# A change to a kernel

A Trainium2 kernel in raw Bass. Each change is traced through the code before it is run; then its result is given, and at the end why.

## The inputs

From the reference program:

~~~python
D_MODEL = 1024
BATCH = 1
SEQ = 256
DEPTH = 2
DEC_BATCH = 8
DEC_SEQ = 8
PAST_LEN = 2048
PAGE_SIZE = 128
GLA_HEADS = 4
GLA_DK = 64
GLA_DV = 128
GLA_RANK = 16
GLA_TAU = 16.0
GLA_CHUNK = 64
SB_HEADS = 4
SB_DIM = 64
SB_BLOCK = 128
SB_BIAS_INIT = -8.0
CONV_CH = 256
CONV_WIDTH = 31
D_FF = 2816
EPS = 1e-6
GLA_QK = GLA_HEADS * GLA_DK
GLA_V = GLA_HEADS * GLA_DV
SB_W = SB_HEADS * SB_DIM
MIX_WIDTH = GLA_V + SB_W + CONV_CH
IN_SIZES = (GLA_QK, GLA_QK, GLA_V, GLA_V, GLA_RANK, SB_W, SB_W, SB_W, 2 * CONV_CH)
IN_COLS = sum(IN_SIZES)
kernel_name = "hymba_gla_stickbreak_conformer_macaron_step"
_drawn_inputs = setup_inputs
def setup_inputs(seed: int = 0) -> dict:
    key = jax.random.key(seed)
    keys = jax.random.split(key, 32)
    f32 = jnp.float32
    nrm = lambda i, shape, scale: jax.random.normal(keys[i], shape, f32) * scale
    gain = lambda i, shape: 1.0 + 0.02 * jax.random.normal(keys[i], shape, f32)
    n_pages = PAST_LEN // PAGE_SIZE
    n_used = DEC_BATCH * n_pages
    n_pool = n_used + (n_used + 3) // 4
    page_table = jax.random.permutation(keys[4], n_pool)[:n_used].reshape(DEC_BATCH, n_pages).astype(jnp.int32)
    L, D, F = DEPTH, D_MODEL, D_FF
    return {
        'x_prompt': nrm(0, (BATCH, SEQ, D), 1.0),
        'x_sample': nrm(1, (DEC_BATCH, DEC_SEQ, D), 1.0),
        'cache_sb_k': nrm(2, (L, n_pool, PAGE_SIZE, SB_HEADS, SB_DIM), 1.0),
        'cache_sb_v': nrm(3, (L, n_pool, PAGE_SIZE, SB_HEADS, SB_DIM), 1.0),
        'page_table': page_table,
        'state_gla': nrm(5, (L, DEC_BATCH, GLA_HEADS, GLA_DK, GLA_DV), 1.0),
        'state_conv': nrm(6, (L, DEC_BATCH, CONV_WIDTH - 1, CONV_CH), 0.5),
        'ffn1_norm_pre': gain(7, (L, D)),
        'ffn1_norm_post': gain(8, (L, D)),
        'ffn1_w_gate': nrm(9, (L, D, F), D ** -0.5),
        'ffn1_w_up': nrm(10, (L, D, F), D ** -0.5),
        'ffn1_w_down': nrm(11, (L, F, D), F ** -0.5),
        'mix_norm_pre': gain(12, (L, D)),
        'mix_norm_post': gain(13, (L, D)),
        'w_in': nrm(14, (L, D, IN_COLS), D ** -0.5),
        'gla_w_a2': nrm(15, (L, GLA_RANK, GLA_QK), GLA_RANK ** -0.5),
        'gla_b_a': nrm(16, (L, GLA_QK), 0.1),
        'gla_norm': gain(17, (L, GLA_V)),
        'sb_bias': SB_BIAS_INIT + nrm(28, (L, SB_HEADS), 0.1),
        'conv_w': nrm(18, (L, CONV_WIDTH, CONV_CH), CONV_WIDTH ** -0.5),
        'conv_b': nrm(19, (L, CONV_CH), 0.02),
        'conv_norm_g': gain(20, (L, CONV_CH)),
        'conv_norm_b': nrm(21, (L, CONV_CH), 0.02),
        'w_out': nrm(22, (L, MIX_WIDTH, D), MIX_WIDTH ** -0.5),
        'ffn2_norm_pre': gain(23, (L, D)),
        'ffn2_norm_post': gain(24, (L, D)),
        'ffn2_w_gate': nrm(25, (L, D, F), D ** -0.5),
        'ffn2_w_up': nrm(26, (L, D, F), D ** -0.5),
        'ffn2_w_down': nrm(27, (L, F, D), F ** -0.5),
    }
def setup_inputs(seed=0):
    import zlib
    import numpy as np
    out = dict(_drawn_inputs(seed))
    spreads = {}
    factors = {'ffn1_norm_post': 2.881,
     'gla_norm': 14.361,
     'sb_bias': 8.0,
     'conv_norm_g': 16.857,
     'conv_norm_b': 16.859,
     'ffn2_norm_pre': 3.912,
     'ffn2_norm_post': 16.243,
     'mix_norm_post': 3.111}
    for name, (base, spread) in spreads.items():
        noise = np.random.default_rng([zlib.crc32(name.encode()), seed]).standard_normal(out[name].shape)
        drawn = base * np.exp(spread * noise) if base else spread * noise
        out[name] = __import__('jax').numpy.asarray(drawn.astype(out[name].dtype))
    for name, factor in factors.items():
        out[name] = (out[name] * factor).astype(out[name].dtype)
    return out
~~~

## The kernel

This version passes the check below. Parts that the changes do not touch are left out, as marked.

~~~python
from contextlib import ExitStack
import numpy as np
import concourse.bass as bass
from concourse import mybir
ALU = mybir.AluOpType
ACT = mybir.ActivationFunctionType
F32 = mybir.dt.float32
F32R = mybir.dt.float32r
U8 = mybir.dt.uint8
I32 = mybir.dt.int32
P = 128
D = 1024
# ... lines 13 to 16 left out
TP = 256
DB, DT = 8, 8
TS = DB * DT
T = TP + TS
NT = 3
G = 4
PAGES = 16
H = 4
# ... lines 25 to 32 left out
SLOTS = 8
LEAD = 6
# ... lines 35 to 40 stand in the diff
            + [("sv", c, 2064 + P * c) for c in range(2)] + [("gv", c, 512 + P * c) for c in range(4)]
            + [("gg", c, 1024 + P * c) for c in range(4)])
NIN = len(UNITS_IN)
# ... lines 44 to 46 left out
U_OUT = U_IN + NIN
# ... lines 48 to 58 left out
def constants():
    i = np.arange(P)
    parts, at, n = [], {}, 0
    def put(name, a):
# ... lines 63 to 65 left out
        at[name] = (n, n + a.shape[1])
        n += a.shape[1]
        parts.append(full)
    put("ident", np.eye(P))
    put("mean_d", np.full((P, P), 1.0 / D))
    put("mean_dv", np.full((P, P), 1.0 / DV))
    put("mean_ch", np.full((P, P), 1.0 / 256))
    put("ones", np.ones((P, P)))
    put("from_here", (i[:, None] >= i[None, :]).astype(np.float32))
    seg = np.ones(T)
    seg[[0, P]] = 0
    seg[TP::DT] = 0
    put("gla_keep", np.tile(seg, (P, 1)))
    put("causal", np.where(i[:, None] < i[None, :], 0, NEG))
    b, t = i[:TS] // DT, i[:TS] % DT
    qbatch, qhead, qt_ = i // 32, i // DT % H, i % DT
    mask = [np.where((b[None, :] == G * g + qbatch[:, None]) & (t[None, :] < qt_[:, None]), 0, NEG) for g in range(DB // G)]
    put("new_mask", np.concatenate(mask, 1))
# ... lines 84 to 95 stand in the diff
w_loaded0 w_loaded1 w_loaded2 w_loaded3 w_loaded4 w_loaded5 w_loaded6 w_loaded7 w_hi w_lo w_used act_step dve_step par_turned par_placed
par_ready sq_ready sx_done x_mean f7_ready gate_r gt_ready r_ready h_hi h_lo v_turned v_placed x_ready gate_act gate_up gu_hi gu_lo f_ready
fsq_ready ss_done post_mean zin_act zin_dve glu_ready cleared cst_turned cst_placed rs_placed sk_turned sk_placed
cso_turned cso_placed loga_pre loga_x loga_neg loga_l b_ready qk_d qk_e qk_ready qk_used att_done rect_done gates_ready khat_d khat_e khat_ready
knat_turned knat_ready knm_ready s1_prod st_prod s1_ready s2_ready st_done o_prod o_sq o_mean o_r o_read o_done
# ... lines 101 to 108 left out
def scored(l, it):
    return 2 * min(it + 1, TURNED[l]) + max(it + 1 - TURNED[l], 0)
# ... lines 111 to 119 stand in the diff
             wn_ready=1, wn_turned=1, wn_placed=1, sk_turned=1, sk_placed=2, cso_turned=1, cso_placed=2, v_turned=6, v_placed=18,
             kz_loaded=256 if TURNED[l] else 0, kp_loaded0=256 + 64 * max(TURNED[l] - 1, 0), kp_loaded1=256 + 64 * max(TURNED[l] - 1, 0),
             ks_loaded0=256 + keys_loaded(l, ITS, 0), ks_loaded1=256 + keys_loaded(l, ITS, 1),
             vs_loaded0=256, vs_loaded1=256, vp_loaded0=256, vp_loaded1=256,
# ... lines 124 to 133 stand in the diff
    return at("zin_act", m - 12) if m < 19 else at("zin_dve", m - 5)
def slots():
    slot = []
    for l in range(L):
# ... lines 138 to 140 left out
        slot += [attn + m if m < 4 else other + (m - 4) % 4 for m in range(NIN)]
# ... lines 142 to 160 left out
        self.eng, self.own, self.count, self.last = eng, own, {}, None
# ... lines 162 to 165 left out
        self.last = (sem, self.count[sem.name])
# ... lines 167 to 175 left out
def build(nc, ins, outs):
    stack = ExitStack()
    top = [nc.sbuf_base + 31 & ~31]
    def sb(name, shape, dt=F32, at=None):
        size = int(np.prod(shape[1:])) * (1 if dt == U8 else 4)
        size = size + 31 & ~31
        where = top[0] if at is None else at[0]
        if at is None:
            top[0] += size
        else:
# ... lines 186 to 192 stand in the diff
    w_l = sb("w_l", [P, SLOTS, 8, P], F32R, at=[raw_at])
    w_at = top[0]
# ... lines 195 to 207 left out
    rsT = sb("rsT", [P, NT])
# ... lines 209 to 236 left out
    gq = sb("gq", [P, 2, T], at=a)
    gk = sb("gk", [P, 2, T], at=a)
    gv = sb("gv", [P, NT, 512], at=a)
    knm = sb("knm", [TS, DB, 256], at=[a[0]])
# ... lines 241 to 243 left out
    qt = sb("qt", [P, 2, 2, T], at=a)
# ... lines 245 to 249 left out
    osq = sb("osq", [P, H, T], at=[a[0]])
    kt = sb("kt", [P, 2, 2, T], at=a)
    att = sb("att", [P, NT, H, P], at=a)
    s_at = [a[0]]
    s1 = sb("s1", [P, 2, DV], at=s_at)
    s2 = sb("s2", [P, 2, DV], at=s_at)
# ... lines 256 to 261 stand in the diff
    kx_ = sb("kx_", [P, 2, 8, P], at=k_at)
    assert k_at[0] <= nc.sbuf_usable_end
    kpz = sb("kpz", [P, 2, G, 2, 256], at=[a[0]])
    wT = sb("wT", [P, ITS, 4, P], at=[a[0]])
    yt = sb("yt", [P, NT, D], at=[a[0]])
# ... lines 267 to 275 left out
    kn = sb("kn", [P, NT, 256], at=a)
# ... lines 277 to 286 left out
    xn = nc.alloc_sbuf_tensor_at("xn", [P, NT, D], F32, offset=base)
    parn = nc.alloc_sbuf_tensor_at("parn", [NPAR, L, P], F32, offset=base + NT * D * 4)
# ... lines 289 to 293 left out
        return bank[n + (0 if i % 2 else 4)]
    def cst_(name, rows=P, cols=None):
# ... lines 296 to 302 stand in the diff
    def page_ids(eng, regs, it, batches):
        for i, b in enumerate(batches):
# ... lines 305 to 316 left out
    def halo(c):
        return dd[:, 1, c, 0:HALO + TP]
    def windows(c):
        first = halo(c)
        return bass.AP(first.tensor, first.offset, [first.ap[0], [DT, TP // DT], [1, EXT]])
# ... lines 322 to 328 left out
    with nc.Block() as block:
        @block.sync
        def _(sp_):
            ids = [sp_.alloc_register(f"sp_page{i}") for i in range(8)]
            for half in range(2):
                c = slice(half * 512, (half + 1) * 512)
                sp_.dma_start(xn[:, 0:2, c], ins["x_prompt"][0, :, c].rearrange("(n p) d -> p n d", p=P)).then_inc(sm[f"x_loaded{half}"], 16)
                sp_.dma_start(xn[0:TS, 2, c], ins["x_sample"][:, :, c].rearrange("b t d -> (b t) d")).then_inc(sm[f"x_loaded{half}"], 16)
# ... lines 337 to 343 left out
            def ffn(U0, l, wg, wu, wd):
                for f in range(FT):
# ... lines 346 to 349 left out
                    if U0 == 0 and f == 3:
                        sp_.dma_start(level[:, :, :].rearrange("p a b -> p (a b)"), ins["level"]).then_inc(sm["const_loaded"], 16)
# ... lines 352 to 357 left out
                def at(name, n):
                    return sm[name], (per[name] if l else 0) + n
# ... lines 360 to 429 left out
            for g in range(2):
# ... lines 431 to 435 left out
                sp_.dma_start(outs["y_sample"].rearrange("b t d -> (b t) d")[:, c], yt[TS:P, 2, c]).then_inc(sm["x_stored"], 16)
            sp_.wait_ge(sm["x_stored"], 96)
        @block.gpsimd
        def _(pool):
            pool.memset(wa2_all[:, :, :], 0.0).then_inc(sm["wa2_cleared"], 1)
            pool.wait_ge(sm["wa2_cleared"], 1)
            for l in range(L):
                for g in range(4):
                    pool.dma_start(wa2_all[32 * g:32 * g + 16, l, :], ins["gla_w_a2"][l]).then_inc(sm["row_loaded"], 16)
                pool.dma_start(sbb_all[:, l, :], ins["sb_bias"][l:l + 1].to_broadcast([P, H])).then_inc(sm["row_loaded"], 16)
            so = sm["state_out"]
            ids = [pool.alloc_register(f"pool_page{i}") for i in range(4 * G)]
            for l in range(L):
                U = l * U_END
                def at(name, n):
                    return sm[name], (per[name] if l else 0) + n
# ... lines 452 to 488 left out
                if l:
                    pool.wait_ge(sm["v_used"], l * per["v_used"])
                    pool.wait_ge(so, 80 * l)
                    pool.wait_ge(sm["conv_out"], 48 * l)
# ... lines 493 to 510 left out
                for g in range(2):
                    pool.dma_start(cst[0:4 * HALO, g, :], ins["state_conv"][l, 4 * g:4 * g + 4].rearrange("b k c -> (b k) c")).then_inc(sm["state_loaded"], 16)
                pool.memset(halo(0)[:, 0:HALO], 0.0).then_inc(sm["cleared"], 1)
                pool.wait_ge(*at("cleared", 1))
                pool.memset(halo(1)[:, 0:HALO], 0.0).then_inc(sm["cleared"], 1)
                pool.wait_ge(*at("cleared", 2))
                pool.memset(qb[:, :, :], 0.0).then_inc(sm["cleared"], 1)
# ... lines 518 to 531 stand in the diff
                    pool.dma_start(outs["sample_sb_" + name][l].rearrange("b t h d -> (b t) (h d)"), t[0:TS, 2, :]).then_inc(so, 16)
                for h in range(2, 2 * ITS):
# ... lines 534 to 538 left out
                    if h == 10:
                        pool.wait_ge(*at("cso_placed", 2))
                        pool.dma_start(outs["prompt_conv_state"][l, 0], cso_p[0:HALO, :]).then_inc(sm["conv_out"], 16)
                        for g in range(2):
                            pool.dma_start(outs["sample_conv_state"][l, 4 * g:4 * g + 4].rearrange("b k c -> (b k) c"), cso[0:4 * HALO, g, :]).then_inc(sm["conv_out"], 16)
# ... lines 544 to 547 left out
                for p_ in range(2):
                    pool.dma_start(st[:, :, p_, :], ins["state_gla"][l, :, 2 * p_:2 * p_ + 2].rearrange("b h k v -> (h k) b v")).then_inc(sm["state_loaded"], 16)
# ... lines 550 to 554 left out
                for p_ in range(2):
                    pool.dma_start(outs["sample_gla_state"][l, :, 2 * p_:2 * p_ + 2].rearrange("b h k v -> (h k) b v"), st[:, :, p_, :]).then_inc(sm["st_out"], 16)
            pool.wait_ge(sm["conv_out"], 48 * L)
            pool.wait_ge(so, 80 * L)
            pool.wait_ge(sm["st_out"], 32 * L)
        @block.tensor
        def _(pe):
# ... lines 562 to 737 left out
            for l in range(L):
# ... lines 739 to 741 left out
                def at(name, n):
                    return sm[name], (per[name] if l else 0) + n
# ... lines 744 to 746 left out
                def turn_state():
                    pe.wait_ge(*at("state_loaded", 32))
# ... lines 749 to 756 left out
                    last.then_inc(sm["cst_turned"], 1)
                def turn_values(k_):
                    pe.wait_ge(*at("zin_act", k_ + 1))
                    if k_:
                        pe.wait_ge(*at("v_placed", 3 * k_))
                    else:
                        pe.wait_ge(*at("zn_neg", 1))
                    for n in range(NT):
                        rows = P if n < 2 else TS
                        last = pe.transpose(bank[5][0:rows, n * P:(n + 1) * P], fT[:, 4 + k_ % 2, n * P:n * P + rows], cst_("ident"))
                    last.then_inc(sm["v_turned"], 1)
                def level_free(n_):
                    if n_ == 0:
                        pe.wait_ge(*at("zin_dve", 13))
                        pe.wait_ge(*at("loga_x", 2))
                        pe.wait_ge(*at("wn_placed", 1))
                        pe.wait_ge(*at("sk_placed", 2))
# ... lines 774 to 806 stand in the diff
                        return
                    for b in batches:
# ... lines 809 to 814 left out
                        if h == len(KEYS_EARLY[l]) and b < 2:
                            pe.wait_ge(*at("zin_dve", 4))
# ... lines 817 to 819 left out
                def scores(h):
                    it = h // 2
                    pe.wait_ge(*at("kt_copied", 4 * h + 4))
                    if h == 0:
                        pe.wait_ge(*at("zin_dve", 5))
# ... lines 825 to 834 left out
                def scores_staged(it):
                    pe.wait_ge(*at(f"ks_loaded{it % 2}", keys_loaded(l, it, it % 2)))
                    if it == 0:
                        pe.wait_ge(*at("zin_dve", 5))
# ... lines 839 to 851 left out
                def new_scores():
                    pe.wait_ge(*at("qb_ready", 4))
                    pe.wait_ge(*at("zin_dve", 6))
# ... lines 855 to 866 left out
                def log_gates():
                    pe.wait_ge(sm["row_loaded"], 80 * L)
                    pe.wait_ge(*at("zin_dve", 9))
                    pe.wait_ge(*at("cst_placed", 4))
                    pe.wait_ge(*at("rs_placed", 2))
                    for p_ in range(2):
                        last = pe.matmul(bank[6 + p_][:, 0:T], wa2[:, p_ * P:(p_ + 1) * P], glr[:, :], start=True, stop=True)
                    last.then_inc(sm["loga_pre"], 1)
                def turn_rows():
                    pe.wait_ge(*at("loga_x", 2))
# ... lines 877 to 882 left out
                def turn_conv():
                    pe.wait_ge(*at("sk_placed", 2))
                    pe.wait_ge(*at("wn_placed", 1))
                    for c in range(2):
                        pe.wait_ge(*at("conv_packed", c + 1))
                        pe.wait_ge(*at("glu_ready", 3 + c))
# ... lines 889 to 892 left out
                def turn_khat():
                    pe.wait_ge(*at("khat_ready", 2))
                    pe.wait_ge(*at("rect_done", 6))
# ... lines 896 to 901 left out
                    last.then_inc(sm["knat_turned"], 1)
# ... lines 903 to 913 left out
                def new_values(g):
                    if g:
                        pe.wait_ge(*at("so_done", 4 * g))
                    else:
                        pe.wait_ge(*at("rect_done", 6))
# ... lines 919 to 943 left out
                for m in range(4, NIN):
                    u, out = U + U_IN + m, in_bank(m)[:, 0:T]
                    if m < 7:
# ... lines 947 to 953 left out
                        continue
# ... lines 955 to 960 left out
                    if m in SCORES_AT[l]:
# ... lines 962 to 969 stand in the diff
                    if m == M_LR:
# ... lines 971 to 988 left out
                    if m == 12:
# ... lines 990 to 997 stand in the diff
                    if m >= 20:
# ... lines 999 to 1003 left out
                def gla_outputs(pair):
# ... lines 1005 to 1010 stand in the diff
                        mm(h, slice(TP, T), gv[:, 2, vh[h]], att[:, 2, h, 0:TS])
                    pe.wait_ge(*at("s1_ready", 1))
                    pe.wait_ge(*at("state_loaded", 64))
                    for h in pair:
                        r, p_ = head(h)
                        mm(h, slice(P, TP), s1[r, p_, :], qt[r, 0, p_, P:TP])
                    for b in range(DB):
                        c = slice(TP + DT * b, TP + DT * b + DT)
                        for h in pair:
                            r, p_ = head(h)
                            last = mm(h, c, st[r, b, p_, :], qt[r, 0, p_, c], end=(b == DB - 1))
                            if b == DB - 1:
                                last.then_inc(sm["o_prod"], 1)
                def gla_means(pair):
                    for h in pair:
# ... lines 1026 to 1052 left out
                pe.wait_ge(*zin_done(at, NIN - 1))
# ... lines 1054 to 1056 left out
                pe.wait_ge(*at("knat_ready", 2))
# ... lines 1058 to 1110 left out
                pe.wait_ge(*at("knm_ready", 1))
# ... lines 1112 to 1145 left out
        def _(act):
# ... lines 1147 to 1217 left out
            def ffn(k2, M, U0):
# ... lines 1219 to 1223 left out
                if k2 % 2:
                    act.wait_ge(sm["state_out"], (k2 + 1) // 2 * per["state_out"])
                    act.wait_ge(sm["conv_out"], (k2 + 1) // 2 * per["conv_out"])
# ... lines 1227 to 1247 left out
            for l in range(L):
                U = l * U_END
                M1 = 3 * l + 1
                def at(name, n):
                    return sm[name], (per[name] if l else 0) + n
# ... lines 1253 to 1256 left out
                def place_state():
                    act.wait_ge(*at("cst_turned", 1))
                    act.wait_ge(*at("cleared", 2))
                    for g in range(2):
                        for c in range(2):
                            dst = ext[c][:, TP // DT + 4 * g:TP // DT + 4 * g + 4, 0:HALO]
                            A(nsa(dst, bank[7][:, (2 * g + c) * 120:(2 * g + c + 1) * 120].rearrange("p (b t) -> p b t", b=4), ACT.Copy), sm["cst_placed"])
                    A(nsa(rsT[:, 0:2], bank[7][:, 480:482], ACT.Copy), sm["rs_placed"])
                    A(nsa(rsT[0:TS, 2:3], bank[7][0:TS, 482:483], ACT.Copy), sm["rs_placed"])
                def place_queries():
                    act.wait_ge(*at("cleared", 3))
                    act.wait_ge(*at("zin_dve", 2))
                    for h2 in range(2):
                        r = slice(h2 * DK, (h2 + 1) * DK)
                        for p_ in range(2):
                            dst = qb[r, p_, :].rearrange("p (b h q) -> p b h q", h=H, q=DT)[:, :, 2 * p_ + h2, :]
                            A(nsa(dst, qs[r, p_, TP:T].rearrange("p (b q) -> p b q", q=DT), ACT.Copy), sm["qb_ready"])
                def place_values(k_):
# ... lines 1275 to 1281 stand in the diff
                def decays(n_):
                    act.wait_ge(*at("qk_d", n_))
                    d = dd[:, n_ % 2, :, 0:T if n_ <= 3 else TP]
                    A(nsa(d, d, ACT.Abs))
                    A.settle()
# ... lines 1287 to 1297 stand in the diff
                    for b in batches:
                        act.wait_ge(*at("kt_turned", 4 * h + b - b % 2 + 2))
                        if h >= 2:
                            act.wait_ge(*at("kt_used", h - 1))
                        A(nsa(half_keys(kT[l][:, h % 2], b), turned_half(2 + b % 2), ACT.Copy), sm["kt_copied"])
# ... lines 1303 to 1326 left out
                for m in range(7, NIN):
                    what = UNITS_IN[m][0]
                    for h in TURNS[l].get(m, (None,)):
# ... lines 1330 to 1341 left out
                        if m == 7:
                            act.wait_ge(*at("zin_dve", 6))
                            A(nsa(fT[:, 4, :], fT[:, 4, :], ACT.Sigmoid), sm["glu_ready"])
                        if m == 8:
                            act.wait_ge(*at("zin_dve", 8))
# ... lines 1347 to 1356 left out
                    if m == 8:
                        for c in range(2):
                            act.wait_ge(*at("conv_packed", c + 1))
                            A(nsa(ext[c][:, 0:TP // DT, :], windows(c), ACT.Copy), sm["glu_ready"])
                    if m == 9:
                        act.wait_ge(*at("loga_pre", 1))
                        for p_ in range(2):
                            A(nsa(dd[:, 0, p_, :], bank[6 + p_][:, 0:T], ACT.Identity, bias=par("gla_b_a", p_)), sm["loga_x"])
                    if m == 10:
                        act.wait_ge(*at("zn_lw", 1))
                        A(nsa(zn[:, :, :], zn[:, :, :], ACT.Exp), sm["wn_ready"])
                        act.wait_ge(*at("loga_neg", 1))
                        A(nsa(dd[:, 1], dd[:, 1], ACT.Exp))
                        A.settle()
# ... lines 1371 to 1377 stand in the diff
                        A(nsa(skn[0:TS, 2, :], bank[6][0:TS, 256:512], ACT.Copy), sm["sk_placed"])
                    if m == 12:
                        decays(1)
                        act.wait_ge(*at("cso_turned", 1))
                        A(nsa(cso[0:4 * HALO, 0:2, :], bank[7][0:4 * HALO, :].rearrange("p (g c) -> p g c", g=2), ACT.Copy), sm["cso_placed"])
                        A(nsa(cso_p[0:HALO, :], bank[6][0:HALO, 0:256], ACT.Copy), sm["cso_placed"])
# ... lines 1384 to 1386 left out
                    if m == 20:
                        act.wait_ge(*at("khat_d", 2))
                        A(nsa(dd[:, 0], dd[:, 0], ACT.Exp, scale=1.0 / 16), sm["khat_e"])
                        A(nsa(dd[:, 1], bb[:, :, :], ACT.Exp, scale=1.0 / 16), sm["khat_e"])
                        A(nsa(aend[:, :, 0:2], bb[:, :, P - 1:TP:P], ACT.Exp, scale=1.0 / 16), sm["khat_e"])
# ... lines 1392 to 1397 stand in the diff
                        place_weights(m - 20)
                    if m == 22:
                        weights(7)
                    if what in ("gv", "sv"):
                        act.wait_ge(sm["w_used"], U + U_IN + m + 1)
                        A(nsa(fT[:, 4 + (m + 1) % 2, :], in_bank(m)[:, 0:T], ACT.Copy), sm["zin_act"])
                act.wait_ge(*at("knat_turned", 1))
                act.wait_ge(sm["w_used"], U + U_IN + NIN)
                A(nsa(kn[:, 0:2, :], bank[6][:, :].rearrange("p (n c) -> p n c", n=2), ACT.Copy), sm["knat_ready"])
                A(nsa(kn[0:TS, 2, :], bank[4][0:TS, 0:256], ACT.Copy), sm["knat_ready"])
                act.wait_ge(*at("s1_prod", 1))
                act.wait_ge(*at("conv_out", 48))
                A(nsa(s1[:, :, :].rearrange("p a v -> p (a v)"), bank[5][:, 0:256], ACT.Copy), sm["s1_ready"])
                def squares(pair):
                    for h in pair:
                        act.wait_ge(*at("o_prod", h + 1))
                        A(nsa(osq[:, h, :], bank[O_BANK[h % 2]][:, 0:T], ACT.Square), sm["o_sq"])
                def norms(pair):
                    for h in pair:
# ... lines 1417 to 1431 left out
                act.wait_ge(*at("zin_dve", NIN - 6))
# ... lines 1433 to 1482 left out
        def _(dve):
# ... lines 1484 to 1541 left out
            def new_states(l, pairs):
                for pair in pairs:
                    dve.wait_ge(sm["st_prod"], l * per["st_prod"] + STATE_ORDER.index(pair) + 1)
# ... lines 1545 to 1575 left out
            def ffn(k2, M, U0):
                g0 = FT * k2
                settle_in(M, U0)
                if k2 % 2:
                    dve.wait_ge(sm["state_out"], (k2 + 1) // 2 * per["state_out"])
                    dve.wait_ge(sm["conv_out"], (k2 + 1) // 2 * per["conv_out"])
                for i in range(FT // 2):
                    for t in range(2):
# ... lines 1584 to 1602 left out
                        if k2 % 2 and i == 5 and t == 0:
                            dve.wait_ge(sm["st_out"], (k2 + 1) // 2 * per["st_out"])
# ... lines 1605 to 1659 left out
            for l in range(L):
# ... lines 1661 to 1663 left out
                def at(name, n):
                    return sm[name], (per[name] if l else 0) + n
# ... lines 1666 to 1671 left out
                def conv():
                    c, k = divmod(taps[0], TAPS)
                    x, out = ext[c][:, :, k:k + DT], yT[:, c, :].rearrange("p (s t) -> p s t", t=DT)
                    if k == 0:
                        dve.wait_ge(*at("glu_ready", 3 + c))
# ... lines 1677 to 1686 left out
                def blocks(t, w, half=None):
# ... lines 1688 to 1690 left out
                    v = t[:, :, 0:TP].rearrange("p a (n t) -> p a n t", t=2 * w)
                    return v if half is None else v[:, :, :, half * w:half * w + w]
                def decay(n_, done):
                    w = LEVELS[n_ - 1]
# ... lines 1695 to 1697 left out
                    V(dve.tensor_tensor(blocks(dd[:, n_ % 2], w), x, ref.to_broadcast(x.shape), ALU.subtract), sm["qk_d"])
                def scale(n_):
                    w = LEVELS[n_ - 1]
# ... lines 1701 to 1720 stand in the diff
                    b_ = in_bank(m)[:, 0:T]
                    if what in ("gq", "sq"):
                        V(dve.scalar_tensor_tensor((gq if what == "gq" else qs)[:, c, :], b_, DK ** -0.5, rs[:, :], ALU.mult, ALU.mult), sm["zin_dve"])
                    elif what == "glr":
                        V(dve.tensor_tensor(glr[:, :], b_, rs[:, :], ALU.mult), sm["zin_dve"])
                    else:
                        dst = {"a": yT, "g": fT[:, 4:6, :], "gg": gate, "gk": gk, "sk": ks}[what]
                        V(dve.tensor_tensor(dst[:, c, :], b_, rs[:, :], ALU.mult), sm["zin_dve"])
# ... lines 1729 to 1751 left out
                for m in range(7, NIN):
                    room[0] += TAPS_AT[l].get(m, 0)
                    if m == 8:
# ... lines 1755 to 1758 left out
                        dve.wait_ge(*at("cst_placed", 4))
                        for c in range(2):
                            dve.wait_ge(*at("glu_ready", c + 1))
                            if c == 0:
                                dve.wait_ge(*at("cleared", 2))
# ... lines 1764 to 1768 left out
                            V(dve.tensor_copy(cst[:, c, 0:DB * HALO].rearrange("p (b t) -> p b t", b=DB),
                                              ext[c][:, TP // DT:, DT:]), sm["conv_packed"])
                    if m == 9:
# ... lines 1772 to 1774 left out
                        for g in range(DB // G):
                            V(dve.tensor_tensor_scan(sn[:, g, ::-1], cst_("ones", cols=TS), tn[:, g, ::-1], 0.0, ALU.mult, ALU.add))
                        V.settle()
                        V(dve.tensor_tensor(zn[:, :, :], zn[:, :, :], sn[:, :, :], ALU.subtract), sm["zn_lw"])
                    if m == 10:
                        dve.wait_ge(*at("loga_x", 2))
                        dve.wait_ge(*at("glu_ready", 4))
                        V(dve.scalar_tensor_tensor(dd[:, 1], dd[:, 0], -1.0, dd[:, 0], ALU.mult, ALU.min), sm["loga_neg"])
                    if m == 11:
                        dve.wait_ge(*at("loga_l", 1))
                        V(dve.scalar_tensor_tensor(dd[:, 0], dd[:, 0], 0.0, dd[:, 1], ALU.min, ALU.subtract))
                        done = V.last
                        tap()
                        dve.wait_ge(*done)
# ... lines 1789 to 1800 stand in the diff
                        scaled = scale(m - 12)
                        tap()
                        if m < 18:
                            decay(m - 10, scaled)
                    if m == 20:
                        dve.wait_ge(*scaled)
                        for d, x in ((dd[:, 0, :, 0:TP], bb[:, :, 0:TP]), (dd[:, 0, :, TP:T], bb[:, :, TP:T])):
                            n = P if x.shape[2] == TP else DT
                            x = x.rearrange("p a (n t) -> p a n t", t=n)
# ... lines 1810 to 1824 stand in the diff
                    if m in SCORES_AT[l]:
                        log_weights(SCORES_AT[l][m])
                    if m == NIN - 1:
                        scaled_in(m)
                    tap(room[0])
                    if m < 13 or 19 <= m < NIN - 1:
# ... lines 1831 to 1836 left out
                def place_outputs(g):
                    dve.wait_ge(*at("oq_turned", g + 1))
                    for p_ in range(2):
                        for h2 in range(2):
                            r = slice(h2 * DK, (h2 + 1) * DK)
                            c0 = TP + 32 * g
                            src = bank[7][r, 256 + p_ * P:256 + (p_ + 1) * P].rearrange("p (b h q) -> p b h q", h=H, q=DT)[:, :, 2 * p_ + h2, :]
# ... lines 1844 to 1873 left out
                def gla_gated(pair):
                    dve.wait_ge(*at("gates_ready", 1))
# ... lines 1876 to 1931 left out
def head(h):
    return slice((h % 2) * DK, (h % 2 + 1) * DK), h // 2
# ... lines 1934 to 1956 left out
~~~

## The check

Each version is built for the chip and then run in the instruction-level simulator with its race detector on. The run must end, and the outputs must be finite and agree with the reference within bounds. A version can fail by a data race, a semaphore race, a deadlock, NaN or inf, wrong values, a read of memory that it has not written, or a refusal by the build. The simulator fills memory that was never written with NaN and refuses most reads of bytes that still belong to an earlier tile.

## Change 1, to the kernel above

~~~diff
--- before.py
+++ after.py
@@ -35,6 +35,7 @@
 DOWN = ((0, 8), (8, 7), (15, 7))
 TOK = (0, P, T - P)
 LEVELS = (1, 2, 4, 8, 16, 32, 64)
+NEAR, NB = 6, 32
 UNITS_IN = ([("sq", c, 1552 + P * c) for c in range(2)] + [("sk", c, 1808 + P * c) for c in range(2)]
             + [("a", 0, 2320), ("g", 0, 2576), ("a", 1, 2448), ("g", 1, 2704)] + [("glr", 0, 1536)]
             + [("gq", c, P * c) for c in range(2)] + [("gk", c, 256 + P * c) for c in range(2)]
@@ -84,12 +85,12 @@
     put("head_of", (qhead[:, None] == np.arange(H)[None, :]).astype(np.float32))
     put("batch_of", (b[:, None] == np.arange(DB)[None, :]).astype(np.float32))
     put("eps", np.full((P, 1), EPS))
-    level = np.zeros((P, 8, P), np.uint8)
-    level[:, 0] = np.eye(P)
-    for n_, w in enumerate(LEVELS):
-        s, q = i[:, None], i[None, :]
+    level = np.zeros((P, NEAR, NB), np.uint8)
+    s, q = i[:, None] % NB, i[None, :NB]
+    level[:, 0] = s == q
+    for n_, w in enumerate(LEVELS[:NEAR - 1]):
         level[:, n_ + 1] = (s // (2 * w) == q // (2 * w)) & (s % (2 * w) < w) & (q % (2 * w) >= w)
-    return np.concatenate(parts, 1), at, level.reshape(P, 8 * P)
+    return np.concatenate(parts, 1), at, level.reshape(P, NEAR * NB)
 CONST, AT, LEVEL = constants()
 SEMAPHORES = """
 wa2_cleared const_loaded x_loaded0 x_loaded1 x_stored x_turned x_placed pre_loaded pre_turned pre_placed par_loaded row_loaded state_loaded state_out st_out conv_out
@@ -111,9 +112,9 @@
 def unit_of(l, it, b):
     return sum(ITS - n for n in TURNED[:l]) * G + (it - TURNED[l]) * G + b
 def per_layer(l):
-    n = dict(state_loaded=64, state_out=80, st_out=32, conv_out=48, cst_turned=1, cst_placed=4, rs_placed=2, cleared=9, zin_act=6,
-             zin_dve=NIN - 6, glu_ready=4, loga_pre=1, loga_x=2, loga_neg=1, loga_l=1, b_ready=2, qk_d=7, qk_e=7, qk_ready=7, qk_used=12,
-             att_done=20, rect_done=6, gates_ready=1, khat_d=2, khat_e=4, khat_ready=2, knat_turned=1, knat_ready=2, knm_ready=1,
+    n = dict(state_loaded=64, state_out=80, st_out=32, conv_out=48, cst_turned=1, cst_placed=4, rs_placed=2, cleared=10, zin_act=6,
+             zin_dve=NIN - 6, glu_ready=4, loga_pre=1, loga_x=2, loga_neg=1, loga_l=1, b_ready=2, qk_d=7, qk_e=7, qk_ready=7, qk_used=8,
+             att_done=6, rect_done=10, gates_ready=1, khat_d=2, khat_e=4, khat_ready=2, knat_turned=1, knat_ready=2, knm_ready=1,
              s1_prod=1, s1_ready=1, s2_ready=2, st_prod=4, st_done=16, o_prod=4, o_sq=4, o_mean=4, o_r=4, o_read=4, o_done=4, conv_packed=2,
              conv_y=2, conv_mean=1, conv_d=2, conv_v=2, conv_var=1, conv_r=1, conv_n=2, conv_done=2, bq_ready=1, qb_ready=4, pz_prod=1,
              pz_neg=3, pz_l=3, pz_sp=3, pz_cum=1, pz_lw=3, pz_w=3, po_prod=1, po_done=1, zn_prod=1, zn_neg=1, zn_l=1, zn_lw=1,
@@ -124,10 +125,6 @@
              kt_turned=8 * TURNED[l], kt_copied=8 * TURNED[l], kt_used=scored(l, ITS - 1), z_placed=ITS, z_l=ITS, lw_ready=ITS, w_ready=ITS, wt_turned=ITS,
              wt_placed=ITS, v_used=2 * ITS, oq_placed=2, oq_turned=2, so_done=8, mix_hi=8, mix_lo=8)
     return n
-def level_parts(n_):
-    return n_ + 1 + min(n_ + 1, 4)
-def level_copies(n_):
-    return 2 * (min(n_ + 1, 6) + min(n_ + 1, 4))
 def zin_done(at, m):
     if m < 13:
         return at("zin_dve", m + 1)
@@ -186,7 +183,7 @@
             at[0] += size
         return nc.alloc_sbuf_tensor_at(name, shape, dt, offset=where)
     const = sb("const", [P, CONST.shape[1]])
-    level = sb("level", [P, 8, P], U8)
+    level = sb("level", [P, NEAR, NB], U8)
     xT = sb("xT", [P, KD, T])
     raw_at = top[0]
     raw = sb("raw", [P, SLOTS, 8, P])
@@ -256,6 +253,7 @@
     cso = sb("cso", [P, 2, 256], at=[a[0]])
     cst = sb("cst", [P, 2, 256], at=a)
     skn = sb("skn", [P, NT, 256], at=a)
+    near = sb("near", [P, NT, H, NB], at=a)
     assert a[0] >= end_ffn and gul_at + 11 * T * 4 <= st_at and st_end <= gul_end
     k_at = [end_ffn]
     kn_ = sb("kn_", [P, 2, 4, 256], at=k_at)
@@ -296,7 +294,9 @@
         lo, hi = AT[name]
         return const[0:rows, lo:hi if cols is None else lo + cols]
     turned_keys = nc.dram_tensor("turned_keys", [L, ITS, G, P, 2, 4, P], F32, kind="Internal").ap()
-    bank = [stack.enter_context(nc.psum_tensor(f"bank{i}", [P, 512], F32)) for i in range(8)]
+    bank = [stack.enter_context(nc.psum_tensor(f"bank{i}", [P, 512], F32)) for i in range(6)]
+    pair = stack.enter_context(nc.psum_tensor("pair", [P, 2, 512], F32))
+    bank += [pair[:, 0], pair[:, 1]]
     sm = {name: stack.enter_context(nc.semaphore(name)) for name in SEMAPHORES.split()}
     w_loaded = [sm[f"w_loaded{s}"] for s in range(SLOTS)]
     per = per_layer(0)
@@ -518,14 +518,16 @@
                 pool.wait_ge(*at("cleared", 3))
                 pool.memset(att[:, :, :, :], 0.0).then_inc(sm["cleared"], 1)
                 pool.wait_ge(*at("cleared", 4))
+                pool.memset(near[:, :, :, :], 0.0).then_inc(sm["cleared"], 1)
+                pool.wait_ge(*at("cleared", 5))
                 pool.memset(qt[:, :, :, :], 0.0).then_inc(sm["cleared"], 1)
-                pool.wait_ge(*at("cleared", 5))
+                pool.wait_ge(*at("cleared", 6))
                 pool.memset(kt[:, :, :, :], 0.0).then_inc(sm["cleared"], 1)
-                pool.wait_ge(*at("cleared", 6))
+                pool.wait_ge(*at("cleared", 7))
                 pool.memset(wTn[:, :, :], 0.0).then_inc(sm["cleared"], 1)
-                pool.wait_ge(*at("cleared", 7))
+                pool.wait_ge(*at("cleared", 8))
                 pool.memset(gv[TS:P, 2, :], 0.0).then_inc(sm["cleared"], 1)
-                pool.wait_ge(*at("cleared", 8))
+                pool.wait_ge(*at("cleared", 9))
                 pool.memset(svn[TS:P, 2, :], 0.0).then_inc(sm["cleared"], 1)
                 def store_rows(name, t):
                     pool.dma_start(outs["prompt_sb_" + name][l, 0].rearrange("(n p) h d -> p n (h d)", p=P), t[:, 0:2, :]).then_inc(so, 16)
@@ -774,33 +776,33 @@
                         pe.wait_ge(*at("cso_placed", 2))
                     else:
                         pe.wait_ge(*at("qk_ready", n_))
-                        pe.wait_ge(*at("att_done", level_copies(n_ - 1)))
+                        pe.wait_ge(*at("att_done", min(n_, NEAR)))
                     if n_ == 7:
                         pe.wait_ge(*at("rect_done", 4))
-                def level_prompt(n_):
+                def near_bank(h, j):
+                    return bank[6 + h % 2][NB * j:NB * j + NB, 0:2 * NT * NB].rearrange("p (n q c) -> p n q c", n=NT, q=2)
+                def level_near(n_):
                     level_free(n_)
                     q_ = gq if n_ == 0 else qt[:, n_ % 2]
                     k_ = gk if n_ == 0 else kt[:, n_ % 2]
+                    for n in range(NT if n_ < 4 else 2):
+                        for h in range(H):
+                            r, p_ = head(h)
+                            for j in range(4 if n < 2 else 2):
+                                c = slice(n * P + NB * j, n * P + NB * j + NB)
+                                last = pe.matmul(near_bank(h, j)[:, n, p_, :], k_[r, p_, c], q_[r, p_, c], start=True, stop=True)
+                    last.then_inc(sm["qk_used"], 1)
+                def level_far(n_):
+                    level_free(n_)
+                    q_, k_ = qt[:, n_ % 2], kt[:, n_ % 2]
                     w = LEVELS[n_ - 1]
                     for n in range(2):
                         for h in range(H):
                             r, p_ = head(h)
-                            if n_ < 6:
-                                c = slice(n * P, (n + 1) * P)
-                                last = pe.matmul(bank[6 + h % 2][:, (2 * n + p_) * P:(2 * n + p_ + 1) * P], k_[r, p_, c], q_[r, p_, c], start=True, stop=True)
-                                continue
                             for c0 in range(0, P, 2 * w):
                                 s0 = n * P + c0
                                 last = pe.matmul(bank[6 + h % 2][c0:c0 + w, (2 * n + p_) * w:(2 * n + p_ + 1) * w],
                                                  k_[r, p_, s0:s0 + w], q_[r, p_, s0 + w:s0 + 2 * w], start=True, stop=True)
-                    last.then_inc(sm["qk_used"], 1)
-                def level_sample(n_):
-                    pe.wait_ge(*at("att_done", level_copies(n_) - 2))
-                    q_ = gq if n_ == 0 else qt[:, n_ % 2]
-                    k_ = gk if n_ == 0 else kt[:, n_ % 2]
-                    for h in range(H):
-                        r, p_ = head(h)
-                        last = pe.matmul(bank[6 + h % 2][0:TS, p_ * TS:(p_ + 1) * TS], k_[r, p_, TP:T], q_[r, p_, TP:T], start=True, stop=True)
                     last.then_inc(sm["qk_used"], 1)
                 def turn_keys(h, batches):
                     if h in KEYS_EARLY[l]:
@@ -962,8 +964,6 @@
                         scores_staged(SCORES_AT[l][m])
                     if m == 8:
                         new_scores()
-                    if 14 <= m < 18:
-                        level_sample(m - 14)
                     if m == 22:
                         turn_khat()
                     pe.wait_ge(*zin_done(at, m - 7 if m < 9 else m - 2))
@@ -990,8 +990,10 @@
                         turn_conv()
                     if 14 <= m < 20:
                         turn_values(m - 14)
-                    if 13 <= m < 21:
-                        level_prompt(m - 13)
+                    if 13 <= m < 19:
+                        level_near(m - 13)
+                    if 19 <= m < 21:
+                        level_far(m - 13)
                     if m == 22:
                         new_values(0)
                         values(0)
@@ -1005,6 +1007,7 @@
                     def mm(h, cols, lhs, rhs, first=False, end=False):
                         return pe.matmul(bank[O_BANK[h % 2]][:, cols], lhs, rhs, start=first, stop=end, skip_group_check=True)
                     vh = [slice(h * DV, (h + 1) * DV) for h in range(H)]
+                    pe.wait_ge(*at("rect_done", 10))
                     for h in pair:
                         mm(h, slice(0, P), gv[:, 0, vh[h]], att[:, 0, h, :], True)
                         mm(h, slice(P, TP), gv[:, 1, vh[h]], att[:, 1, h, :])
@@ -1275,7 +1278,7 @@
                     dst, c0 = (svn, k_ * P) if k_ < 2 else (gv, (k_ - 2) * P)
                     act.wait_ge(*at("v_turned", k_ + 1))
                     if k_ == 0:
-                        act.wait_ge(*at("cleared", 9))
+                        act.wait_ge(*at("cleared", 10))
                     for n in range(NT):
                         rows = P if n < 2 else TS
                         A(nsa(dst[0:rows, n, c0:c0 + P], bank[5][0:rows, n * P:(n + 1) * P], ACT.Copy, scale=rsT[0:rows, n:n + 1]), sm["v_placed"])
@@ -1287,11 +1290,16 @@
                     A(nsa(d, d, ACT.Exp, scale=-1.0 / 16), sm["qk_e"])
                 def place_rects(n_):
                     w = LEVELS[n_ - 1]
-                    act.wait_ge(*at("qk_used", level_parts(n_)))
+                    act.wait_ge(*at("qk_used", n_ + 1))
                     for h2 in range(2):
                         for c0 in range(0, P, 2 * w):
                             A(nsa(att[c0:c0 + w, 0:2, h2::2, c0 + w:c0 + 2 * w].rearrange("p n h t -> p (n h) t"),
                                   bank[6 + h2][c0:c0 + w, 0:4 * w].rearrange("p (a t) -> p a t", a=4), ACT.Copy), sm["rect_done"])
+                def place_near():
+                    act.wait_ge(*at("att_done", NEAR))
+                    for j in range(4):
+                        r, n = slice(NB * j, NB * j + NB), NT if j < 2 else 2
+                        A(nsa(att[r, 0:n, :, NB * j:NB * j + NB].rearrange("p n h t -> p (n h) t"), near[r, 0:n].rearrange("p n h t -> p (n h) t"), ACT.Copy), sm["rect_done"])
                 def copy_keys(h, batches):
                     if h in KEYS_EARLY[l]:
                         return
@@ -1371,7 +1379,7 @@
                         A(nsa(dd[:, 1], dd[:, 1], ACT.Ln, bias=1.0), sm["loga_l"])
                     if m == 11:
                         act.wait_ge(*at("wn_turned", 1))
-                        act.wait_ge(*at("cleared", 7))
+                        act.wait_ge(*at("cleared", 8))
                         A(nsa(wTn[0:TS, :, :].rearrange("p g c -> p (g c)"), bank[6][0:TS, 0:256], ACT.Copy), sm["wn_placed"])
                         act.wait_ge(*at("sk_turned", 1))
                         A(nsa(skn[:, 0:2, :], bank[7][:, :].rearrange("p (n c) -> p n c", n=2), ACT.Copy), sm["sk_placed"])
@@ -1392,6 +1400,8 @@
                         A(nsa(aend[:, :, 2:10], bb[:, :, TP + DT - 1:T:DT], ACT.Exp, scale=1.0 / 16), sm["khat_e"])
                     if m in (19, 20):
                         place_rects(m - 13)
+                    if m == 20:
+                        place_near()
                     if 14 <= m < 20:
                         place_values(m - 14)
                     if m >= 20:
@@ -1701,20 +1711,18 @@
                     i = n_ % 2
                     dve.wait_ge(*at("qk_e", n_))
                     if n_ >= 3:
-                        dve.wait_ge(*at("qk_used", level_parts(n_ - 2)))
+                        dve.wait_ge(*at("qk_used", n_ - 1))
                     V(dve.tensor_tensor(blocks(qt[:, i], w, 1), blocks(gq[:, :, :], w, 1), blocks(dd[:, i], w, 1), ALU.mult))
                     V(dve.tensor_tensor(blocks(kt[:, i], w, 0), blocks(gk[:, :, :], w, 0), blocks(dd[:, i], w, 0), ALU.mult), sm["qk_ready"])
                     return V.last
-                def place_prompt(n_):
-                    dve.wait_ge(*at("qk_used", level_parts(n_ - 1) + 1))
-                    for h2 in range(2):
-                        V(dve.copy_predicated(att[:, 0:2, h2::2, :].rearrange("p n h t -> p (n h) t"), level[:, n_:n_ + 1, :].to_broadcast([P, 4, P]),
-                                              bank[6 + h2][:, :].rearrange("p (a t) -> p a t", a=4)), sm["att_done"])
-                def place_sample(n_):
-                    dve.wait_ge(*at("qk_used", level_parts(n_)))
-                    for h2 in range(2):
-                        V(dve.copy_predicated(att[0:TS, 2, h2::2, 0:TS], level[0:TS, n_:n_ + 1, 0:TS].to_broadcast([TS, 2, TS]),
-                                              bank[6 + h2][0:TS, 0:2 * TS].rearrange("p (a t) -> p a t", a=2)), sm["att_done"])
+                def place_level(n_):
+                    dve.wait_ge(*at("qk_used", n_ + 1))
+                    k = 2 * (NT if n_ < 4 else 2)
+                    if n_:
+                        dve.wait_ge(*at("att_done", n_))
+                    V(dve.copy_predicated(near[:, :, :, :].rearrange("p n (q r) c -> p r (n q) c", r=2)[:, :, 0:k],
+                                          level[:, n_, :].unsqueeze(1).unsqueeze(1).to_broadcast([P, 2, k, NB]),
+                                          pair[:, :, 0:k * NB].rearrange("p r (a c) -> p r a c", c=NB)), sm["att_done"])
                 def scaled_in(m):
                     what, c, _ = UNITS_IN[m]
                     dve.wait_ge(sm["w_used"], U + U_IN + m + 1)
@@ -1789,12 +1797,10 @@
                         for p_ in range(2):
                             V(dve.tensor_tensor_scan(bb[:, p_, :], cst_("gla_keep"), dd[:, 0, p_, :], 0.0, ALU.mult, ALU.add), sm["b_ready"])
                     if m == 12:
-                        dve.wait_ge(*at("cleared", 6))
+                        dve.wait_ge(*at("cleared", 7))
                         dve.wait_ge(sm["const_loaded"], 48)
                         decay(1, at("b_ready", 2))
                         decay(2, at("b_ready", 2))
-                    if 14 <= m < 18:
-                        place_sample(m - 14)
                     if 13 <= m < 20:
                         if m == 13:
                             dve.wait_ge(*at("zin_dve", 13))
@@ -1810,15 +1816,13 @@
                             V(dve.tensor_tensor(d.rearrange("p a (n t) -> p a n t", t=n), x[:, :, :, n - 1:n].to_broadcast(x.shape), x, ALU.subtract), sm["khat_d"])
                     if m == 21:
                         dve.wait_ge(*at("khat_e", 4))
-                        dve.wait_ge(*at("qk_used", level_parts(6)))
+                        dve.wait_ge(*at("qk_used", 7))
                         V(dve.tensor_tensor(kt[:, 0], gk[:, :, :], dd[:, 0], ALU.mult), sm["khat_ready"])
                         V(dve.tensor_tensor(qt[:, 0], gq[:, :, :], dd[:, 1], ALU.mult), sm["khat_ready"])
                     lo(U + U_IN + m + 2)
                     tap()
                     if 13 <= m < 19:
-                        if m > 13:
-                            dve.wait_ge(*at("att_done", level_copies(m - 14)))
-                        place_prompt(m - 13)
+                        place_level(m - 13)
                     for h in TURNS[l].get(m, ()):
                         if h >= 2 and h % 2 == 0:
                             log_weights(h // 2 - 1)
~~~

### Trace

**Step 1, the hunks in order.**
- `NEAR, NB = 6, 32` are added.
- `level` shrinks from [P,8,P] to [P,6,32] u8.
- Per-layer counts: `cleared` 9→10, `qk_used` 12→8, `att_done` 20→6, `rect_done` 6→10. `level_parts` and `level_copies` go.
- A new SBUF tile `near` [P,NT,H,NB] follows `skn`.
- Banks 6 and 7 become one PSUM tensor `pair`.
- Pool gains a memset of `near`, and later `cleared` values rise by one.
- PE: `level_prompt`/`level_sample` become `level_near` (n_ 0..5) and `level_far` (6, 7). `gla_outputs` waits `rect_done` 10.
- ACT: `place_near` is added and waits are renumbered.
- DVE: `place_level` replaces `place_prompt`/`place_sample`, and waits are renumbered.

**Step 2, mask.** `s = i % 32`, `q` = 0..31, and `level[:,0]` is `s == q`. For w = 1,2,4,8,16 the block 2w is at most 32, so each level lies inside a 32-aligned diagonal block. Levels w = 32 and 64 go to `level_far`. The reshape gives P × 192, and the tile holds 192 bytes per partition. Sample sequences are 8 long; diagonal plus w = 1,2,4 is n_ 0..3, which agrees with `NT if n_ < 4 else 2`.

**Step 3, space.** `near` is 3·4·32·4 = 1536 bytes; `level` loses 1024 − 192 = 832. What stands after `near` moves by 704 bytes net. The total cannot be formed because sizes are left out. `assert a[0] >= end_ffn` becomes easier. `s1` and `s2` take 2048 bytes from `s_at`, the size of `cst`, so they do not reach `near`. `kpz`, `wT` and `yt` start at the new `a[0]`, after it.

**Step 4, PSUM.** Six tensors of 2 KiB and `pair` of 4 KiB fill 16 KiB. `pair[:, 0]` is [P,512], sliced as before. Does a local name hide `pair`? `new_states` and `gla_gated` bind it only inside themselves, and `place_level` is a sibling. A `for pair` directly in the DVE body would make the closure unbound; those lines are left out.

**Step 5, near matmuls.** For h = 0, j = 0, n = 0: output bank 6 rows 0:32, columns 0:32. For h = 3, j = 3, n = 1: bank 7 rows 96:128, columns 64+32 to 128. For n = 2, j is 0 or 1, and `c` ends at 2·128+64 = 320 = T. Output starts are 0, 32, 64 and 96, the column-tile starts that the Trainium skill's TensorE page allows. Could two row tiles write one bank together? Heads with r = 0:64 go to bank 6 and r = 64:128 to bank 7, so each bank sees one row tile. Every matmul has start and stop; cleared bits leave the data, as the PSUM page says, and nothing accumulates.

**Step 6, DVE operands.** `near` strides are n 128, h 32, c 1. With h = 2q + r, r has stride 32, q 64 and n 128, so (n q) merges to stride 64, count 6. Source column a·32+c with a = 2n+q equals the matmul's n·64+p_·32. r picks the bank as `h % 2` does. Shapes are [P,2,k,32] for output, mask and data. Three free dimensions already occur in `tensor_tensor(blocks(...))`. One tensor input is in PSUM, and the SBUF mask starts at partition 0.

**Step 7, unwritten PSUM.** At k = 6 the copy reads rows 64..127, columns 128..191, which n = 2 does not write. Is that NaN? `log_gates` earlier wrote `bank[6 + p_][:, 0:T]`, all rows and columns 0..319, on both banks. The stale values are finite and land in `near[64:128, 2]`. `place_near` uses `n = 2` for j ≥ 2, so it never reads them.

**Step 8, clears.** The order is halo0, halo1, qb, att, near, qt, kt, wTn, gv, svn: ten. DVE's `cleared` 7 covers near, qt and kt before `place_level(0)`. ACT's 8 covers wTn and, being later than 4, att; 10 covers gv and svn. The pool waits each value before the next memset.

**Step 9, counts.** `qk_used` is 6 + 2 = 8 and `att_done` is 6. `rect_done`: `place_rects(6)` gives 2·2 = 4, `place_rects(7)` gives 2, `place_near` gives 4, total 10. All match the table. `turn_khat`'s 6 still means the banks have been read, since `place_near` reads only SBUF.

**Step 10, buffers and banks.** `scale(3)` rewrites index 1 after `qk_used` 2, meaning levels 0 and 1 are finished. `scale(7)` waits 6, so level 5 is finished. At m = 21 the wait for 7 covers level 6's use of index 0. `level_near(1)` waits `att_done` 1, when `place_level(0)` has read both banks. `level_far(6)` waits 6; `level_far(7)` adds `rect_done` 4. The in-place chain on `near` has its own wait, `att_done` n_. ACT and DVE never read banks 6 and 7 together here: rects need `qk_used` 7, which follows `att_done` 6.

**Step 11, deadlock.** At m = 13 PE issues level 0 and DVE does `scale(1)` then `place_level(0)`. At m = 14 PE's level 1 needs `qk_ready` 1 and `att_done` 1, both from DVE's m = 13. At m = 18 level 5 needs 5 and 5, from m = 17. At m = 19 `level_far(6)` needs `qk_ready` 6 and `att_done` 6, from m = 18, while `scale(7)` needs `qk_used` 6, from PE's m = 18. At m = 20 PE needs `rect_done` 4, given at ACT's m = 19 after `qk_used` 7. ACT's m = 20 gets 8 from PE's m = 20, then `place_near`. No cycle appears.

**Step 12, att.** `place_near` writes rows 32j, columns 32j, for n 0..1 and, for j < 2, n = 2. `place_rects` writes blocks off this diagonal. Both are on ACT, and the zeroing came earlier. PE reads `att` after `pe.wait_ge(*at("rect_done", 10))`. The (n h) merges hold: `att` has h stride P and n stride 4P.

**Step 13, layer reuse.** The layer 1 memset of `near` must follow layer 0's ACT read. That read precedes `rect_done` 10 and so `gla_outputs`, whose `att` reads the adjacent att memset must also follow. Whether `near` overlaps `kn_`/`kx_`, and what the pool waits for there, is in left-out lines.

**Step 14, weighing.** No printed line shows a fault. The riskiest access is `copy_predicated` from both banks over all 128 partitions, closed by `qk_used` n_+1, the earlier `log_gates` write, and `place_near`'s row limit. The alias of `near` and the name `pair` remain unseen. A pass is forecast.

Verdict before the run: it passes the check (chance of passing: 77 in 100).

### Result

The version passed the check. It also gave the right result on a Trainium2 chip.

## Why change 1 passed

A near version failed with a data race:

~~~text
PsumBankConflict: PSUM bank conflict (core 0): PE WRITE(pair) and the earlier DVE READ(pair) both use PSUM bank 6, partitions 0-31, and nothing orders them: the earlier instruction is DVE instruction #310 and engine PE is only synchronized with DVE instructions through #307.
Prior Instruction I-19287 : DVE CopyPredicated wait:S[qk_used]>=1 out=[dt.float32@near_104_set:[[384, 128], [32, 2], [64, 6], [1, 32]]] in=[dt.uint8@level_50_set:[[192, 128], [0, 2], [0, 6], [1, 32]], dt.float32@pair_set:[[1024, 128], [512, 2], [1, 192]]]  update:S[att_done]++1
[cut]
~~~

From that version to this one:

~~~diff
--- before.py
+++ after.py
@@ -777,10 +777,9 @@
                     else:
                         pe.wait_ge(*at("qk_ready", n_))
-                    if n_ >= 2:
-                        pe.wait_ge(*at("att_done", min(n_ - 1, NEAR)))
+                        pe.wait_ge(*at("att_done", min(n_, NEAR)))
                     if n_ == 7:
                         pe.wait_ge(*at("rect_done", 4))
-                def near_bank(h, n_, j):
-                    return bank[6 + h % 2][NB * j:NB * j + NB, n_ % 2 * 256:n_ % 2 * 256 + 2 * NT * NB].rearrange("p (n q c) -> p n q c", n=NT, q=2)
+                def near_bank(h, j):
+                    return bank[6 + h % 2][NB * j:NB * j + NB, 0:2 * NT * NB].rearrange("p (n q c) -> p n q c", n=NT, q=2)
                 def level_near(n_):
                     level_free(n_)
@@ -792,5 +791,5 @@
                             for j in range(4 if n < 2 else 2):
                                 c = slice(n * P + NB * j, n * P + NB * j + NB)
-                                last = pe.matmul(near_bank(h, n_, j)[:, n, p_, :], k_[r, p_, c], q_[r, p_, c], start=True, stop=True)
+                                last = pe.matmul(near_bank(h, j)[:, n, p_, :], k_[r, p_, c], q_[r, p_, c], start=True, stop=True)
                     last.then_inc(sm["qk_used"], 1)
                 def level_far(n_):
@@ -1724,5 +1723,5 @@
                     V(dve.copy_predicated(near[:, :, :, :].rearrange("p n (q r) c -> p r (n q) c", r=2)[:, :, 0:k],
                                           level[:, n_, :].unsqueeze(1).unsqueeze(1).to_broadcast([P, 2, k, NB]),
-                                          pair[:, :, n_ % 2 * 256:n_ % 2 * 256 + k * NB].rearrange("p r (a c) -> p r a c", c=NB)), sm["att_done"])
+                                          pair[:, :, 0:k * NB].rearrange("p r (a c) -> p r a c", c=NB)), sm["att_done"])
                 def scaled_in(m):
                     what, c, _ = UNITS_IN[m]
~~~

The most fragile point is the reuse of banks 6 and 7 from one level to the next. PE writes level n_ with `near_bank`, and DVE reads it with `copy_predicated` from `pair`. `pe.wait_ge(*at("att_done", min(n_, NEAR)))` makes PE hold level n_ until DVE has read level n_-1. For level 1 that is `att_done` 1, which the DVE copy that waits for `qk_used` 1 gives on completion.

The near version put odd levels at column 256 of each bank and waited only for `att_done` n_-1, and only from level 2 on. Level 1 therefore had no `att_done` wait. The message names DVE #310, waiting `S[qk_used]>=1` and updating `att_done`, so it is the level 0 copy. PE was synchronized only through #307. The PE write is not named by level; level 1 is likely. Its 192 columns from 256 do not overlap the 192 from 0, yet both lie in bank 6, partitions 0-31.

The deciding rule is that two engines need an order per bank and quadrant, not per address. It is on the Trainium skill's PSUM page, and the message reports it the same way. The DVE queue order and `qk_used` n_+1 cover the other direction, and `place_near` keeps the stale sample rows out of `att`.

The trace in hindsight. The forecast was right. Step 10 decided it: `level_near(1)` waits for `att_done` 1, when both banks have been read, and rects follow `att_done` 6. The recounts hold: 4 + 2 + 4 = 10 for `rect_done`, 6 + 2 = 8 for `qk_used`, ten clears, 704 bytes net. The near version's message shows the strides 32, 64 and 1 that step 6 derived for `near`. The pass settles in the simulator the open points of steps 4 and 13: the name `pair` is bound, and no race was found where `near` may share bytes with `kn_` or `kx_`. Steps 3, 4 and 13 rested partly on left-out lines. The chip run gave the right result as well.

To carry over. When a change moves PSUM results that one engine writes and another reads, check that the writer's wait covers the last read of the whole bank and quadrant; splitting the bank into two column halves does not allow the wait to lag by one level.
